# A change to a kernel

A Trainium2 kernel in raw Bass. Each change is traced through the code before it is run; then its result is given, and at the end why.

## The inputs

From the reference program:

~~~python
D_MODEL = 1024
BATCH = 1
SEQ = 1024
DEPTH = 1
GRID_W = 64
CTX_LEN = 256
N_FOURIER_GROUPS = 4
FOURIER_GROUP_W = 128
FOURIER_W = N_FOURIER_GROUPS * FOURIER_GROUP_W
N_HEADS = 8
QK_NOPE = 64
QK_ROPE = 32
HEAD_QK = QK_NOPE + QK_ROPE
V_DIM = 64
Q_LORA = 256
KV_LORA = 128
MLA_W = N_HEADS * V_DIM
N_BRANCH = 2
D_FF = 4 * D_MODEL
D_IN = FOURIER_W + Q_LORA + KV_LORA + QK_ROPE + N_BRANCH * D_MODEL
ROPE_THETA = 10000.0
Q_BLOCK = 128
EPS = 1e-6
DEPTH_2 = 2
N_MEM = 256
D_MAIN = D_MODEL
N_POOL_GROUPS = 4
POOL_WINDOWS = (2, 4, 8, 16)
POOL_GROUP = D_MAIN // N_POOL_GROUPS
FOX_HEADS = 16
FOX_HEAD_DIM = D_MAIN // FOX_HEADS
MEM_HEADS = 4
MEM_HEAD_DIM = 128
D_MEM = MEM_HEADS * MEM_HEAD_DIM
D_MIX = D_MAIN + D_MEM
D_IN_2 = 2 * D_MIX
N_A = DEPTH_2 // 2
N_B = DEPTH_2 - N_A
ALPHA = (2 * DEPTH_2) ** 0.25
BETA = (8 * DEPTH_2) ** -0.25
LN_EPS = 1e-5
_drawn_inputs = setup_inputs
def setup_inputs(seed=0):
    out = dict(first_inputs(seed))
    for name, value in second_inputs(seed + 1).items():
        if name != "x":
            out[name + "_2"] = value
    return out
def setup_inputs(seed=0):
    import zlib
    import numpy as np
    out = dict(_drawn_inputs(seed))
    spreads = {}
    factors = {'ctx': 8.0,
     'c_ctx': 6.529,
     'norm1_g': 7.826,
     'b_gate': 8.0,
     'q_norm_g': 8.0,
     'w_qb': 3.868,
     'kv_norm_g': 8.0,
     'q_gain': 8.0,
     'k_gain': 8.0,
     'mem_2': 3.037,
     'w_mem_kv_2': 2.868,
     'pool_scale_2': 3.3}
    for name, (base, spread) in spreads.items():
        noise = np.random.default_rng([zlib.crc32(name.encode()), seed]).standard_normal(out[name].shape)
        drawn = base * np.exp(spread * noise) if base else spread * noise
        out[name] = __import__('jax').numpy.asarray(drawn.astype(out[name].dtype))
    for name, factor in factors.items():
        out[name] = (out[name] * factor).astype(out[name].dtype)
    return out
~~~

## The kernel

This version passes the check below. Parts that the changes do not touch are left out, as marked.

~~~python
import math
from contextlib import ExitStack
import concourse.bass as bass
import numpy as np
from concourse import mybir
ALU = mybir.AluOpType
ACT = mybir.ActivationFunctionType
AXX = mybir.AxisListType.X
F = mybir.dt.float32
R = mybir.dt.float32r
P = 128
T = 1024
CTX = 256
KEYS = T + CTX
D = 1024
KT = D // P
HALF = 512
PW = 1024
NH, NOPE, ROPE, VD = 8, 64, 32, 64
QK = NOPE + ROPE
FW = 512
NG = 4
QL = 256
FF = 4 * D
FOX = 16
# ... lines 26 to 34 left out
for _name, _w in (("c", 8), ("cc", 8), ("ada_b", 48), ("n1", 8), ("n2", 8), ("b_gate", 16), ("qng", 2),
                  ("kvng", 1), ("qg", 1), ("kg", 1), ("ln_g", 16), ("ln_b", 16), ("pscale", 8), ("bf", 1)):
# ... lines 37 to 50 stand in the diff
         ("mem1", 7), ("out1", 8), ("mem2", 7), ("out2", 8))
# ... lines 52 to 57 left out
def kq_panel(h):
    return 0 if h == 0 else 2 + 3 * ((h - 1) // 2) + (0 if h % 2 else 2)
# ... lines 60 to 76 left out
        [("v", i) for i in range(5)])
# ... lines 78 to 83 stand in the diff
    return gate_place(t) + 1 + 2 * (t in (0, 1, 6, 7))
def tiles_by(n):
    return (STEP0 + STEPS * n) // 8
def stored_by(n):
    return sum(16 if PREP[m][0] == "v" else 32 for m in range(n % 2, n + 1, 2))
# ... lines 89 to 91 left out
POOL_TILES = [("u", 0, 0), ("u", 0, 1), ("gate", 0, 0), ("gate", 0, 1)]
# ... lines 93 to 106 left out
def build(nc, d, out, upto=99, dbg=None):
    ctx = ExitStack()
    with ctx:
# ... lines 110 to 116 left out
        ident = sb("ident", [P, P])
# ... lines 118 to 121 left out
        stat = sb("stat", [P, 16])
# ... lines 123 to 137 left out
        tmp, mrow, tmpr = [], [], []
# ... lines 139 to 145 left out
        def at(name, kb, shape, dt=F):
            n = 4
            for s in shape[1:]:
                n *= s
            assert kb * 1024 + n <= ZONE, (name, kb, n)
            return nc.alloc_sbuf_tensor_at(name, shape, dt, offset=zbase + int(kb * 1024))
        Hhi, Hlo = at("Hhi", 0, [P, KT, T], R), at("Hlo", 32, [P, KT, T], R)
# ... lines 153 to 164 left out
        Fhi, Flo = at("Fhi", 90, [P, KT, FW], R), at("Flo", 106, [P, KT, FW], R)
# ... lines 166 to 169 left out
        QN, QR = (rsr, at("QN_lo", 156, [P, T], R)), (at("QR_hi", 86, [P, HALF], R), at("QR_lo", 88, [P, HALF], R))
        KV = (rsr, tmpr[1])
# ... lines 172 to 179 stand in the diff
        Va = [at(f"Va{j}", 104 + 5 * j, [P, 10, P], R) for j in range(2)]
        keyB = [(acc[:, 0:T], acc[:, T:KEYS]), (rs[:, 0:T], at("keyB1", 158, [P, CTX])[:, :])]
        qrate = at("qrate", 159, [P, KT, NH])
        o32 = [at(f"o32{j}", 114 + 4 * j, [P, T]) for j in range(2)]
        At = [at("At_hi", 0, [P, NG, T], R), at("At_lo", 16, [P, NG, T], R)]
        sg = [[rs[:, 0:T], acc[:, 0:T]], [at(f"sg{j}", 64 + 4 * j, [P, T])[:, :] for j in range(2)]]
        mm1, mm2 = at("mm1", 80, [P, T]), at("mm2", 84, [P, T])
        Yhi, Ylo = at("Yhi", 96, [P, KT, T], R), at("Ylo", 128, [P, KT, T], R)
# ... lines 188 to 193 left out
        PMhi, PMlo = at("PMhi", 8, [P, 2, T], R), at("PMlo", 16, [P, 2, T], R)
        Y32 = at("Y32", 48, [P, MT, T])
# ... lines 196 to 201 stand in the diff
        maskc = tmp[1][:, KEYS - P:KEYS]
        maskr = mrow[1]
        VS = [at(f"VS{n}", 48 * n, [P, 8, KT, P], R) for n in range(2)]
        Q1, K1, K2, Vx = ([at(f"{x}{j}", 16 - 16 * j + o, shape, R) for j in range(2)] for x, o, shape in (
# ... lines 206 to 218 left out
        ps = ctx.enter_context(nc.psum_tensor("ps", [P, 8 * HALF], F))
        G = [ps[:, 0:1024], ps[:, 1024:2048]]
        def scratch(name, *shape):
            return nc.dram_tensor(name, shape, F, kind="Internal").ap()
        mk_d = scratch("mk_d", 2, 2, P, MH, CTX)
        mv_d = scratch("mv_d", 2, 2, P, 2, HALF)
        gate_d = scratch("gate_d", 16, P, T)
        qn_d, qr_d = scratch("qn_d", 2, 4, P, T), scratch("qr_d", 2, 2, P, T)
        kn_d, kr_d = scratch("kn_d", 2, 4, P, KEYS), scratch("kr_d", 2, ROPE, KEYS)
# ... lines 228 to 233 stand in the diff
            if name not in sems:
                sems[name] = ctx.enter_context(nc.semaphore(name))
            return sems[name]
        g_free = [S("g_free0"), S("g_free1")]
# ... lines 238 to 240 left out
        def evicted(eng, stage, tiles, i, t):
            if isinstance(i, int):
                t, i = t + tiles * i, 0
            n = T0[stage] + t
            eng.wait_ge(g_free[n % 2], n // 2 + 1 + (tiles // 2) * i + PRIMED["g_free"])
        def pair_of(stage, t):
            n = T0[stage] + t
            return G[n % 2], g_free[n % 2]
        def panels_done(eng, stage, per, i, j):
            eng.wait_ge(S("panel_done"), P0[stage] + per * i + j + 1)
        def pair(pe, stage, tiles, i, t):
            if isinstance(i, int):
                t, i = t + tiles * i, 0
            n = T0[stage] + t
            pe.wait_ge(g_free[n % 2], n // 2 + (tiles // 2) * i + PRIMED["g_free"])
            return G[n % 2]
        def whi_of(w, k):
            return w[:, k * HALF:(k + 1) * HALF]
        def pm_buf(g, t):
# ... lines 260 to 266 stand in the diff
            nc.tensor.matmul(o, wh, xl, start=False, stop=False)
            return nc.tensor.matmul(o, wl, xh, start=False, stop=stop)
# ... lines 269 to 273 left out
        def on(stage):
            return ORDER.index(stage) <= upto
        def sp_program(sp):
            def load_panel(stage, per, i, j):
                if isinstance(i, int):
                    j, i = j + per * i, 0
                n = P0[stage] + LEAD + j
                q = n + per * i
                sp.wait_ge(S("split"), q - 1)
                for to, of in placed(raw[n % 2], q) if isinstance(i, int) else [(raw[n % 2][:, :], d["w"][q + STREAM_GAP])]:
                    sp.dma_start(to, of).then_inc(S(f"loaded{n % 2}"), 16)
            def stream(q):
                if q < P0["gates"]:
                    return 16 + q
                if q < P0["mem"]:
# ... lines 289 to 294 stand in the diff
                g0 = 16 + p0
                if q < P0["dft"]:
# ... lines 297 to 365 left out
            if on("gates"):
# ... lines 367 to 377 left out
                def store_prep(n):
                    kind, x = PREP[n]
                    j = 1 - n % 2
                    done = S(f"pr_stored{n % 2}")
                    sp.wait_ge(S("pr_lo"), n + 1)
                    if kind == "v":
                        sp.dma_start(v_d[:, :, 2 * x:2 * x + 2, :], f32(vst[j][:, :, :, :])).then_inc(done, 16)
                        return
                    for m in range(2):
                        if kind == "kctx":
# ... lines 388 to 395 stand in the diff
                        load_panel("gates", 20, 0, j)
                    if t == 4:
                        sp.wait_ge(S("kr"), 6)
                        for n in range(2):
                            sp.dma_start(kr_d[n], f32(krs[n][NOPE:QK, :])).then_inc(S("kr_stored"), 16)
                    for n in range(len(PREP)):
# ... lines 402 to 407 stand in the diff
                def head_qk(h):
                    a, b = (64 * (h % 2), 64 * (h % 2) + 64), (32 * (h % 4), 32 * (h % 4) + 32)
                    for n in range(2):
                        sp.dma_start(f32(Qa[h % 2][n][0:NOPE, :]), qn_d[n, h // 2, a[0]:a[1], :]).then_inc(S(f"ml_qk{h % 2}"), 16)
                        sp.dma_start(f32(Qa[h % 2][n][NOPE:QK, :]), qr_d[n, h // 4, b[0]:b[1], :]).then_inc(S(f"ml_qk{h % 2}"), 16)
                        sp.dma_start(f32(Ka[h % 2][n][0:NOPE, :]), kn_d[n, h // 2, a[0]:a[1], :]).then_inc(S(f"ml_qk{h % 2}"), 16)
                        if h < 2:
                            sp.dma_start(f32(Ka[h % 2][n][NOPE:QK, :]), kr_d[n]).then_inc(S(f"ml_qk{h % 2}"), 16)
                def head_rates(h):
# ... lines 417 to 437 stand in the diff
                    sp.wait_ge(S("ml_s"), 8 * (h + 1))
                    head_qk(h + 2)
# ... lines 440 to 506 left out
            if on("forget"):
# ... lines 508 to 519 left out
                sp.dma_start(v2_d[1], f32(VS[1][:, :, :, :])).then_inc(S("fx_vst"), 16)
                sp.wait_ge(S("cum_stored"), 16)
            if on("fox"):
                def head_values(h):
# ... lines 524 to 530 stand in the diff
                    sp.dma_start(ncB[:, :], cum_d[h:h + 1, :].to_broadcast([P, T])).then_inc(S("fx_nc"), 16)
# ... lines 532 to 558 left out
            if dbg is not None:
# ... lines 560 to 566 stand in the diff
                b = n % 2
                gp.wait_ge(S(f"loaded{b}"), 16 * (n // 2 + 1 + twice(n) + (per // 2) * i))
                if n >= 2:
                    gp.wait_ge(S("panel_done"), q - 1)
                nc.gpsimd.tensor_tensor(whi[b][:, 0:w], raw[b][:, 0:w], onesf[:, 0:1].to_broadcast([P, w]), ALU.mult).then_inc(S("split_hi"), 1)
                gp.wait_ge(S("split_hi"), q + 1)
                nc.gpsimd.tensor_tensor(wlo[b][:, 0:w], raw[b][:, 0:w], f32(whi[b][:, 0:w]), ALU.subtract).then_inc(S("split"), 1)
            def splits(stage, per, count, i=0):
                for j in range(count):
                    split(P0[stage] + SPLIT_LEAD + j, i, per)
# ... lines 577 to 582 left out
            if on("gates"):
# ... lines 584 to 594 left out
                gp.wait_ge(S("norm_sum"), 3)
                gp.wait_ge(S("pr_s"), 4)
                for x in range(2):
                    c = slice(HALF * x, HALF * x + HALF)
                    split_apart(10 + x, HALF, KV[0][:, c], KV[1][:, c])
# ... lines 600 to 608 stand in the diff
            if on("pool"):
                splits("pool", 0, 21)
# ... lines 611 to 618 left out
        def pe_program(pe):
            def panel(stage, per, i, j):
                if isinstance(i, int):
                    j, i = j + per * i, 0
                n = P0[stage] + j
                pe.wait_ge(S("split"), n + per * i + 1)
                return whi[n % 2], wlo[n % 2]
            def done(last, panels=1):
                last.then_inc(S("panel_done"), panels)
            def blocks(o, wh, wl, xh, xl, ks, first, last, k0=0, w=T, off=0, ready=None):
                for n, b in enumerate(ks):
                    c = off + P * b
                    if ready is not None:
                        ready(k0 + n)
                    for h in range(0, w, HALF):
                        e = min(h + HALF, w)
                        st, sp_ = first and n == 0, last and n == len(ks) - 1
                        ins = mm3(o[:, h:e], wh[:, c:c + P], wl[:, c:c + P], xh[:, k0 + n, h:e], xl[:, k0 + n, h:e], st, sp_)
                return ins
# ... lines 638 to 708 left out
                        tile("lat", 4, 0, t, 4, t, Hhi, Hlo)
# ... lines 710 to 716 left out
            if on("f"):
                for n in range(4):
                    wh, wl = panel("f", 4, 0, n)
                    for tt in range(KT):
                        if n == 0:
                            if tt in (0, 2):
                                pe.wait_ge(g_free[tt // 2], (T0["lat"] + 4) // 2 + PRIMED["g_free"])
                            if tt == 4:
# ... lines 725 to 732 stand in the diff
            if on("gates"):
                def gate_tiles():
                    for t in range(16):
                        wh, wl = panel("gates", 20, 0, gate_place(t))
# ... lines 737 to 831 left out
                for n in range(len(PREP)):
                    if n == 13:
                        pe.wait_ge(S("rates"), 7)
                        nc.tensor.transpose(ps[0:NH * 10, 6 * HALF:6 * HALF + P], krate[:, :, :].rearrange("p h t -> p (h t)"), ident[:, :]).then_inc(S("rates"), 1)
                    head_tile(n)
                    fill(STEPS)
                    if n < SQUARES:
# ... lines 839 to 882 stand in the diff
                                pe.wait_ge(S("ml_out"), 3 * ((t - 4) // 2) + 3)
                        k = [x[0:QK, c0:c1] for x in Ka[h % 2]]
                        last = mm3(ps[:, o * HALF:o * HALF + c1 - c0], q[0], q[1], k[0], k[1], True, True)
                    last.then_inc(S("ml_s"), 1)
                def flips(t):
                    pe.wait_ge(S("ml_e"), t + 1)
                    for g in range(3):
                        if t:
                            pe.wait_ge(S("ml_lo"), 3 * (t - 1) + g + 1)
                        for x, kt in enumerate(keys_of(g)):
                            c = (5 + g) * HALF + P * x
                            last = nc.tensor.transpose(ps[:, c:c + P], tmp[t % 2][:, P * kt:P * kt + P], ident[:, :])
                        last.then_inc(S("ml_t"), 1)
# ... lines 896 to 902 stand in the diff
                    for kt in range(10):
# ... lines 904 to 923 left out
# ... lines 924 to 939 stand in the diff
                        if j == 0:
                            pe.wait_ge(S("y_lo"), 8 + PRIMED["y_lo"])
                        tile("wout", 2, i, j, 2, j, Yhi, Ylo)
            if on("mem"):
                def memory_keys(l, hd):
                    wh, wl = panel("mem", 16, 0, 8 * l + hd)
                    o = pair(pe, "mem", 8, 0, 4 * l + hd)
                    done(blocks(o, wh, wl, Mhi, Mlo, range(KT), True, True, w=CTX))
                def memory_values(l):
                    if l:
                        pe.wait_ge(S("mv"), 2 * l)
                    for n in range(4):
                        wh, wl = panel("mem", 16, 0, 8 * l + 4 + n)
# ... lines 953 to 975 left out
                        tile("mlp", 16, i, t, 16, t, Hb[0], Hb[1], ready=(lambda k: pe.wait_ge(S("ap_lo"), 16 + k + 1)) if t == 0 else None)
                    for t in range(8):
                        tile("mlp", 16, i, 8 + t, 16, 8 + t, Uhi, Ulo,
                             ready=(lambda k: pe.wait_ge(S("u_lo"), 8 * i + k + 1)) if t == 0 else None)
# ... lines 980 to 1141 left out
            if on("fox"):
# ... lines 1143 to 1205 left out
                def values(h, p):
                    n = 2 * p + 1
# ... lines 1208 to 1214 stand in the diff
                        c0 = P if kt == n else 0
# ... lines 1216 to 1263 left out
        def apply_dve(dve, s, n, src, w, lo, hi, row, c0=0, beside=None):
# ... lines 1265 to 1280 left out
        def apply_act(act, s, n, w, hi, scale, shift, c0=0, beside=None, before=None):
# ... lines 1282 to 1298 left out
        def act_program(act):
            def copy(dst, src, sem, func=ACT.Copy, **kw):
                nc.scalar.activation(dst, src, func, **kw).then_inc(sem, 1)
# ... lines 1302 to 1363 left out
            if on("gates"):
# ... lines 1365 to 1415 left out
                act.wait_ge(S("rope_loaded"), 224)
                for n in range(len(PREP)):
                    for t in range(tiles_by(n - 1) if n else 4, tiles_by(n)):
                        gate(t)
                    if n == SQUARES:
# ... lines 1421 to 1426 stand in the diff
                    head_tile(n)
# ... lines 1428 to 1443 stand in the diff
                def flip_hi(t):
# ... lines 1445 to 1473 left out
                other_half(4 * NH - 1)
# ... lines 1475 to 1484 stand in the diff
                with act.Fori(0, 4) as i:
# ... lines 1486 to 1733 left out
        def dve_program(dve):
            def sub(lo, x, hi, sem):
                nc.vector.tensor_tensor(lo, x, f32(hi), ALU.subtract).then_inc(sem, 1)
            def tt(o, a, b, op, sem):
                nc.vector.tensor_tensor(o, a, b, op).then_inc(sem, 1)
# ... lines 1739 to 1741 left out
                for sem in ([S(name)] if name != "g_free" else [S(f"{name}{b}") for b in range(2)]):
# ... lines 1743 to 1829 left out
                nc.vector.tensor_scalar(lat_ms[:, :, 0], ps[:, c0 + 10:c0 + 18], QK * EPS / QL, QK * EPS * EPS, ALU.mult, ALU.add).then_inc(S("aside"), 1)
                nc.vector.tensor_scalar(kr_ms[:, 0, :], ps[:, c0 + 18:c0 + 28], 1.0 / QK, EPS, ALU.mult, ALU.add).then_inc(S("aside"), 1)
# ... lines 1832 to 1854 left out
            if on("gates"):
# ... lines 1856 to 1881 left out
                def rates():
# ... lines 1883 to 1885 left out
                    nc.vector.scalar_tensor_tensor(qrate[:, :, :], ps[:, b + 64:b + 128].rearrange("p (t h) -> p t h", h=NH), 1.0,
                                                   lat_ms[:, :, :].to_broadcast([P, KT, NH]), ALU.mult, ALU.add).then_inc(S("rates"), 1)
                    nc.vector.scalar_tensor_tensor(krate[:, :, :], ps[:, 7 * HALF + 32:7 * HALF + 112].rearrange("p (t h) -> p h t", h=NH), 1.0 / QK,
                                                   kr_ms[:, :, :].to_broadcast([P, NH, 10]), ALU.mult, ALU.add).then_inc(S("rates"), 1)
                    dve.wait_ge(S("rates"), 1)
                    tt(qrate[:, :, :], ps[:, b:b + 64].rearrange("p (t h) -> p t h", h=NH), qrate[:, :, :], ALU.add, S("rates"))
# ... lines 1892 to 1910 stand in the diff
                    col_ = neg_max[:, 8 * (h % 2) + qt:8 * (h % 2) + qt + 1]
# ... lines 1912 to 1964 left out
                add(4 * NH - 1)
# ... lines 1966 to 1984 stand in the diff
# ... lines 1985 to 1987 left out
                with dve.Fori(0, 4) as i:
                    for j in range(2):
                        panels_done(dve, "wout", 2, i, j)
                        g, free = pair_of("wout", j)
# ... lines 1992 to 2098 left out
                    nc.vector.tensor_scalar(neg_max[:, x:x + 2], top, -SCALE["mem"], None, ALU.mult).then_inc(S("mem_max"), 1)
# ... lines 2100 to 2373 left out
    gates = _tiles(w_in[:, 928:])
# ... lines 2375 to 2383 left out
    cos, sin = np.cos(ang).astype(np.float32), np.sin(ang).astype(np.float32)
# ... lines 2385 to 2421 left out
    row, colu = (n // 64).astype(np.float32), (n % 64).astype(np.float32)
    ar, ac = row[:, None] * freqs, colu[:, None] * freqs
    ang = np.concatenate([ar, ar, ac, ac], axis=1).T.astype(np.float32)
    cos, sin = np.ones((QK, KEYS), np.float32), np.zeros((QK, KEYS), np.float32)
# ... lines 2426 to 2433 left out
    cos, sin = _rope()
# ... lines 2435 to 2454 left out
~~~

## The check

Each version is built for the chip and then run in the instruction-level simulator with its race detector on. The run must end, and the outputs must be finite and agree with the reference within bounds. A version can fail by a data race, a semaphore race, a deadlock, NaN or inf, wrong values, a read of memory that it has not written, or a refusal by the build. The simulator fills memory that was never written with NaN and refuses most reads of bytes that still belong to an earlier tile. The race detector takes semaphore waits and drains, with what follows from them, as order. Queue order serves between TensorE's matmuls and transposes, except in the row-tile case below; on another engine it does not order a compute instruction's write after an earlier compute instruction's read, whatever the distance. It also counts as data races, when nothing orders them, two engines on one PSUM bank and 32-partition quadrant, reads included; two matmuls from different row tiles of one tiling mode into one bank and quadrant; and two Pool instructions in which different Q7 cores both read or both write the same 16 partitions, the cores being counted from each operand's start partition. A wait on an engine's compute instruction covers its earlier compute instructions. Most reads of SBUF or PSUM bytes last written under another tensor's name are refused, padding included.

## Change 1, to the kernel above

~~~diff
--- before.py
+++ after.py
@@ -37,14 +37,14 @@
     COLS[_name] = _n
     _n += _w
 NCOLS = _n
-PANELS = (("lat", 4), ("f", 4), ("gates", 20), ("dft", 20), ("merge", 8), ("wout", 8),
+PANELS = (("lat", 4), ("f", 4), ("gates", 20), ("dft", 8), ("merge", 8), ("wout", 8),
           ("mem", 16), ("mlp", 64), ("pool", 21), ("mem1", 7), ("out1", 12), ("foxv", 4), ("forget", 1), ("foxw", 4), ("fox", 25), ("mem2", 7), ("out2", 12))
 P0 = {}
 _n = 0
 for _name, _w in PANELS:
     P0[_name] = _n
     _n += _w
-STREAM_GAP = 13
+STREAM_GAP = 25
 NP = _n + STREAM_GAP
 NPAN = dict(PANELS)
 TILES = (("lat", 4), ("gates", 16), ("merge", 16), ("wout", 8), ("mem", 8), ("mlp", 64), ("pool", 25),
@@ -78,6 +78,18 @@
 SQUARES = 11
 SUMS, ROWS, COLUMNS, STEP0, STEPS = 10, 22, 30, 42, 5
 ROWS_MADE, COLUMNS_MADE = (1, 3, 4, 7), (2, 5, 6, 8)
+DFT_AT = 57
+WAVES = ("C", "S", "C", "S", "C", "S", "C", "S")
+DFT_ORDER = (("P", 0), ("P", 1), ("P", 2), ("P", 3), ("C", 0), ("P", 4), ("P", 5), ("S", 0), ("P", 6), ("P", 7),
+             ("C", 1), ("S", 1), ("C", 2), ("S", 2), ("C", 3), ("S", 3))
+P_BANK = (4, 5, 6, 7, 0, 1, 0, 1)
+HIGH = ("d", "p0", "p1", "p2", "p3", "p4", "p5", "p6", "p7", "w64", "y10", "y11", "row", "e0", "e1", "y20", "y21", "c", "ce0", "ce1") + tuple(f"f{t}" for t in range(8))
+LOW = ("d", "zw", "m0", "m1", "m2", "p0", "p1", "p2", "ze", "p3", "p4", "p5", "p6", "p7", "w64", "wm", "wp", "y10", "y11", "e", "y20", "y21", "c", "ce") + tuple(f"{x}{t}" for t in range(8) for x in "nsg")
+ROWS64 = 63 * 16
+def made_high(name):
+    return HIGH.index(name) + 1
+def made_low(name):
+    return LOW.index(name) + 1
 def gate_place(t):
     return t + 2 * (t >= 2) + 2 * (t >= 8)
 def gate_panels(t):
@@ -172,8 +184,12 @@
         krs = [at("kr_hi", 64, [P, KEYS], R), at("kr_lo", 69, [P, KEYS], R)]
         stg = [[at(f"stg{j}{n}", (64, 74)[j] + 4 * n, [P, T], R) for n in range(2)] for j in range(2)]
         vst = [at(f"vst{j}", (64, 74)[j], [P, NH, 2, P], R) for j in range(2)]
-        ABhi, ABlo = at("ABhi", 0, [P, NG, 2, HALF], R), at("ABlo", 16, [P, NG, 2, HALF], R)
-        Fm = [at("Fm_hi", 32, [P, NG, T], R), at("Fm_lo", 48, [P, NG, T], R)]
+        Draw, Dhi, Dlo = at("Draw", 86, [P, P + 2]), at("Dhi", 87, [P, P + 2], R), at("Dlo", 88, [P, P], R)
+        Phi, Plo = at("Phi", 0, [P, KT, FW], R), at("Plo", 16, [P, KT, FW], R)
+        Y1, Y2 = ([at(f"{x}_{n}", o + 4 * m, [P, 2, HALF], R) for m, n in enumerate(("hi", "lo"))] for x, o in (("Y1", 32), ("Y2", 40)))
+        Wa, Wb, Wm = at("Wa", 48, [P, 8, 2, P]), at("Wb", 64, [P, 8, 2, P]), at("Wm", 72, [P, 8, 2, P])
+        W64, E64, Y1c = at("W64", 56, [P, T], R), at("E64", 60, [P, HALF + 2], R), at("Y1c", 63, [P, 2, 2], R)
+        p2c = [at(f"p2c{j}", 88 + 2 * j, [P, HALF]) for j in range(2)]
         Qa, Ka = ([[at(f"{x}{j}{n}", 122 + 18 * j + o + w * n, [P, 1024 * w // 4], R) for n in range(2)] for j in range(2)] for x, o, w in (
             ("Qa", 0, 4), ("Ka", 8, 5)))
         Ea = [[at(f"Ea{j}{n}", 64 + 20 * j + 10 * n, [P, 10, CTX], R) for n in range(2)] for j in range(2)]
@@ -196,6 +212,9 @@
         Qm = [[at(f"Qm{j}{n}", 24 + 8 * j + 4 * n, [P, T], R) for n in range(2)] for j in range(2)]
         Km = [[at(f"Km{j}{n}", 44 - 4 * j + n, [P, CTX], R) for n in range(2)] for j in range(2)]
         Vm = [[at(f"Vm{j}{n}", 46 - 4 * j + n, [P, 2, P], R) for n in range(2)] for j in range(2)]
+        w64 = tmp[1][0:96, 0:T]
+        row = tmp[0][0:1, 0:HALF]
+        keep = stat[:, 14:15]
         Em = [tmp[0][:, HALF * b:HALF * b + HALF].rearrange("p (q k) -> p q k", q=2) for b in range(2)]
         ETm = [[x[:, HALF * n:HALF * n + HALF].rearrange("p (k c) -> p k c", k=2) for n in range(2)] for x in (accr, tmpr[1])]
         SGm = rs[:, 0:T]
@@ -228,6 +247,7 @@
         rate_d = scratch("rate_d", NH, KEYS)
         v_d = scratch("v_d", P, NH, 10, P)
         cum_d = scratch("cum_d", FOX, T)
+        wr_d, wf_d = scratch("wr_d", NOPE, 8, NG, P), scratch("wf_d", 8, P, 4, P)
         v2_d = scratch("v2_d", 2, P, 8, KT, P)
         sems = {}
         def S(name):
@@ -260,7 +280,7 @@
             return pa[1]
         def pool_count(g, t, s):
             return g * (g + 1) + t * (g + 1) + s + 1
-        PRIMED = {"mk_stored": 1, "mv_stored": 1, "fm_lo": 1, "ab_lo": 1, "y_lo": 1, "n2_acc": 1, "g_free": 1}
+        PRIMED = {"mk_stored": 1, "mv_stored": 1, "y_lo": 1, "n2_acc": 1, "g_free": 1}
         PV = ps[:, 4 * HALF:6 * HALF]
         def mm3(o, wh, wl, xh, xl, start, stop):
             nc.tensor.matmul(o, wh, xh, start=start, stop=False)
@@ -289,6 +309,13 @@
                     return 16 + STREAM_GAP + q
                 return STREAM_GAP + q if q >= P0["mlp"] else q - P0["mem"]
             def placed(buf, q):
+                if P0["dft"] <= q < P0["merge"]:
+                    n = q - P0["dft"]
+                    return [(buf[:, :], d["w"][DFT_AT + n // 2 + (4 if WAVES[n] == "S" else 0)])]
+                if P0["merge"] <= q < P0["wout"]:
+                    t = q - P0["merge"]
+                    return [(buf[:, 0:HALF], wf_d[t].rearrange("p b c -> p (b c)")),
+                            (buf[:, HALF:PW], d["w"][16 + STREAM_GAP + q][:, HALF:PW])]
                 p0 = P0["gates"]
                 if q < p0:
                     return [(buf[:, :], d["w"][stream(q)])]
@@ -388,8 +415,14 @@
                             sp.dma_start(kn_d[m].rearrange("i p c -> p i c")[:, :, T:KEYS], f32(stg[j][m][:, :]).rearrange("p (i c) -> p i c", c=CTX)).then_inc(done, 16)
                         else:
                             sp.dma_start({"q": qn_d, "rope": qr_d, "k": kn_d}[kind][m, x][:, 0:T], f32(stg[j][m][:, :])).then_inc(done, 16)
+                fourier = d["w"][16 + STREAM_GAP + P0["merge"]:16 + STREAM_GAP + P0["wout"]]
+                def turned_row(u):
+                    sp.dma_start(wr_d[u].rearrange("t g c -> t (g c)"), fourier[:, P - u, 0:HALF]).then_inc(S("wf_moved"), 16)
                 for t in range(16):
                     store_gate(t)
+                    for u in range(4 * t, 4 * t + 4):
+                        if u:
+                            turned_row(u)
                     if t == 3:
                         rope_tables()
                     for j in {1: (1, 2, 3), 7: (9, 10, 11)}.get(t, (gate_place(t),)):
@@ -402,6 +435,11 @@
                         if (STEP0 + STEPS * n - 4) // 8 == t:
                             store_prep(n)
                     if t == 13:
+                        sp.wait_ge(S("pr_s"), 6)
+                        sp.wait_ge(S("rope_loaded"), 224)
+                        sp.dma_start(Draw[:, 0:65], d["w"][DFT_AT + 8][:, 0:65]).then_inc(S("rope_loaded"), 16)
+                        sp.dma_start(Draw[:, 65:P], d["w"][DFT_AT + 9][:, 1:64]).then_inc(S("rope_loaded"), 16)
+                        sp.dma_start(Draw[:, P:P + 2], d["w"][DFT_AT + 10][:, 0:2]).then_inc(S("rope_loaded"), 16)
                         sp.wait_ge(S("rates"), 9)
                         sp.dma_start(rate_d.rearrange("h (t p) -> (h t) p", p=P), krows[0:NH * 10, :]).then_inc(S("rate_stored"), 16)
             if on("mla"):
@@ -417,21 +455,37 @@
                     for b, c in zip(keyB[h % 2], (slice(0, T), slice(T, KEYS))):
                         sp.dma_start(b, rate_d[h:h + 1, c].to_broadcast([P, c.stop - c.start])).then_inc(S(f"ml_qk{h % 2}"), 16)
                 def head_v(h):
-                    sp.dma_start(f32(Va[h % 2][:, :, :]), v_d[:, h]).then_inc(S(f"ml_v{h % 2}"), 16)
+                    sp.dma_start(f32(Va[h % 2][:, :, :]), v_d[:, h]).then_inc(S(f"head_v{h % 2}"), 16)
             if on("dft"):
-                for h in range(2):
-                    for j in range(10):
-                        load_panel("dft", 10, h, j)
-                    if h == 0 and on("mla"):
-                        for n in (14, 15):
-                            sp.wait_ge(S(f"pr_stored{n % 2}"), stored_by(n))
-                        sp.wait_ge(S("kr_stored"), 32)
-                        sp.wait_ge(S("rate_stored"), 16)
-                        for x in range(2):
-                            head_qk(x)
-                            head_rates(x)
+                for n in (14, 15):
+                    sp.wait_ge(S(f"pr_stored{n % 2}"), stored_by(n))
+                sp.wait_ge(S("kr_stored"), 32)
+                sp.wait_ge(S("rate_stored"), 16)
+                sp.wait_ge(S("wf_moved"), ROWS64)
+                sp.wait_ge(S("panel_done"), P0["dft"])
+                for s_ in range(2):
+                    r = slice(NOPE * s_, NOPE * s_ + NOPE)
+                    for b in range(2):
+                        g = 2 * b + s_
+                        sp.dma_start(Wa[r, :, b, :], fourier[:, 0:NOPE, P * g:P * g + P].rearrange("t u c -> u t c")).then_inc(S("wf_moved"), 16)
+                        sp.dma_start(Wb[NOPE * s_ + 1:NOPE * s_ + NOPE, :, b, :], wr_d[1:NOPE, :, g]).then_inc(S("wf_moved"), 16)
+                sp.wait_ge(S("dft_lo"), made_low("zw"))
+                for r in (0, 32, 64):
+                    sp.dma_start(tmp[1][r:r + 4, 0:T].rearrange("g (t c) -> g t c", c=P),
+                                 fourier[:, NOPE, 0:HALF].rearrange("t (g c) -> g t c", c=P)).then_inc(S("wf_moved"), 16)
+                if on("mla"):
+                    for x in range(2):
+                        head_qk(x)
+                        head_rates(x)
+                for j in range(8):
+                    if j == 4:
+                        sp.wait_ge(S("dft_lo"), made_low("wp"))
+                        sp.dma_start(wf_d[:, :, 0:2, :].rearrange("t p b c -> p t b c"), Wa[:, :, :, :]).then_inc(S("wf_moved"), 16)
+                        sp.dma_start(wf_d[:, :, 2:4, :].rearrange("t p b c -> p t b c"), Wm[:, :, :, :]).then_inc(S("wf_moved"), 16)
+                        sp.wait_ge(S("wf_moved"), ROWS64 + 16 * 13)
+                    load_panel("dft", 8, 0, j)
             if on("mla"):
-                sp.wait_ge(S("panel_done"), P0["dft"] + 20)
+                sp.wait_ge(S("dft_s"), 8)
                 head_v(0)
                 head_v(1)
                 for h in range(NH - 2):
@@ -524,7 +578,7 @@
                     sp.wait_ge(S("fx_vst"), 16 * (h // 8 + 1))
                     if h >= 2:
                         sp.wait_ge(S("fx_out"), 12 * (h - 1) - 2)
-                    sp.dma_start(f32(Vx[h % 2][:, :, :]), v2_d[h // 8][:, h % 8]).then_inc(S(f"fx_v{h % 2}"), 16)
+                    sp.dma_start(f32(Vx[h % 2][:, :, :]), v2_d[h // 8][:, h % 8]).then_inc(S(f"head_v{h % 2}"), 16)
                 def head_decay(h):
                     if h:
                         sp.wait_ge(S("fx_x"), CHUNKS * h)
@@ -560,7 +614,7 @@
                 dbg(sp, S, at)
         def pool_program(gp):
             def twice(n):
-                two = [P0["gates"] + 2, P0["gates"] + 3] + [P0["fox"] + kq_panel(h) for h in range(FOX)]
+                two = [P0["gates"] + 2, P0["gates"] + 3] + list(range(P0["merge"], P0["wout"])) + [P0["fox"] + kq_panel(h) for h in range(FOX)]
                 return sum(1 for m in two if m <= n and (m - n) % 2 == 0)
             def split(n, i=0, per=0, w=PW):
                 q = n + per * i
@@ -600,9 +654,10 @@
                 for j in range(12, 22):
                     split(P0["gates"] + j)
             if on("dft"):
-                with gp.Fori(0, 2) as i:
-                    splits("dft", 10, 10, i)
-            for stage, per, n in (("merge", 2, 4), ("wout", 2, 4), ("mem", 8, 2), ("mlp", 16, 4)):
+                splits("dft", 0, 8)
+            if on("merge"):
+                splits("merge", 0, 8)
+            for stage, per, n in (("wout", 2, 4), ("mem", 8, 2), ("mlp", 16, 4)):
                 if on(stage):
                     with gp.Fori(0, n) as i:
                         splits(stage, per, per, i)
@@ -725,8 +780,8 @@
                                 pe.wait_ge(S("lat_ctx"), 2)
                         for k in range(2):
                             kt = 2 * n + k
-                            last = mm3(ps[:, tt * HALF:(tt + 1) * HALF], Hhi[:, kt, tt * P:tt * P + P], Hlo[:, kt, tt * P:tt * P + P],
-                                       whi_of(wh, k), whi_of(wl, k), kt == 0, kt == 7)
+                            w, c = slice(HALF * k + P * (tt // 2), HALF * k + P * (tt // 2) + P), slice(HALF * (tt % 2), HALF * (tt % 2) + HALF)
+                            last = mm3(ps[:, tt * HALF:(tt + 1) * HALF], wh[:, w], wl[:, w], Hhi[:, kt, c], Hlo[:, kt, c], kt == 0, kt == 7)
                         if n == 3 and tt < 7:
                             last.then_inc(S("rows_full"), 1)
                     done(last)
@@ -839,44 +894,66 @@
                         square_sums(n)
                 fill(128)
             if on("dft"):
-                for t in (14, 15):
-                    evicted(pe, "gates", 16, 0, t)
+                def channels(t):
+                    b = P_BANK[t] * HALF
+                    if t == 4:
+                        for x in (14, 15):
+                            evicted(pe, "gates", 16, 0, x)
+                    if t >= 6:
+                        pe.wait_ge(S("dft_lo"), made_low(f"p{t - 2}"))
+                    for g in range(NG):
+                        o = ps[:, b:b + HALF].rearrange("p (x g c) -> p g x c", x=2, g=NG)[:, g]
+                        f = (2 * g + t // 4, slice(P * (t % 4), P * (t % 4) + P))
+                        w = [x[:, 0:P].rearrange("p (x c) -> p x c", x=2) for x in (Dhi, Dlo)]
+                        last = mm3(o, Fhi[:, f[0], f[1]], Flo[:, f[0], f[1]], w[0], w[1], True, True)
+                    last.then_inc(S("dft_s"), 1)
+                def cosines(n):
+                    wh, wl = panel("dft", 8, 0, 2 * n)
+                    pe.wait_ge(S("dft_lo"), made_low(f"p{max(2 * n + 1, 3)}"))
+                    for m in range(3):
+                        o = ps[:, (4 + m) * HALF:(5 + m) * HALF] if m < 2 else ps[0:4, 6 * HALF:7 * HALF]
+                        c = slice(P * m, P * m + P) if m < 2 else slice(256, FW, 64)
+                        for k in range(2):
+                            kt = 2 * n + k
+                            last = mm3(o, Phi[:, kt, c], Plo[:, kt, c], whi_of(wh, k), whi_of(wl, k), kt == 0, kt == 7)
+                    for k in range(2):
+                        for x in (Phi, Plo):
+                            kt = 2 * n + k
+                            last = nc.tensor.matmul(ps[0:1, 7 * HALF:8 * HALF], Dhi[:, P:P + 1], x[:, kt, :], start=kt == 0 and x is Phi, stop=kt == 7 and x is Plo)
+                    done(last)
+                def sines(n):
+                    wh, wl = panel("dft", 8, 0, 2 * n + 1)
+                    for b in range(2):
+                        for k in range(2):
+                            kt, c = 2 * n + k, slice(256 + P * b, 256 + P * b + P)
+                            last = mm3(ps[:, (2 + b) * HALF:(3 + b) * HALF], Phi[:, kt, c], Plo[:, kt, c], whi_of(wh, k), whi_of(wl, k), kt == 0, kt == 7)
+                    done(last)
                 pe.wait_ge(S("pr_lo"), len(PREP))
                 pe.wait_ge(S("rates"), 9)
-                for h in range(2):
-                    for part in range(2):
-                        for n in range(4):
-                            wh, wl = panel("dft", 10, h, 4 * part + n)
-                            if n == 0:
-                                pe.wait_ge(S("fm_lo"), 4 * h + PRIMED["fm_lo"])
-                                pe.wait_ge(S("ab_lo"), 8 * h + PRIMED["ab_lo"])
-                            for g in range(NG):
-                                for k in range(2):
-                                    kt = 2 * n + k
-                                    last = mm3(ps[:, (4 * part + g) * HALF:(4 * part + g + 1) * HALF], Fhi[:, kt, P * g:P * g + P],
-                                               Flo[:, kt, P * g:P * g + P], whi_of(wh, k), whi_of(wl, k), kt == 0, kt == 7)
-                            done(last)
-                    for part in range(2):
-                        wh, wl = panel("dft", 10, h, 8 + part)
-                        for g in range(NG):
-                            pe.wait_ge(S("ab_lo"), 8 * h + (4 if part == 0 else 5 + g) + PRIMED["ab_lo"])
-                            last = mm3(ps[:, g * HALF:(g + 1) * HALF], wh[:, 0:P], wl[:, 0:P], ABhi[:, g, part, :], ABlo[:, g, part, :],
-                                       part == 0, part == 1)
-                        done(last)
+                pe.wait_ge(S("dft_hi"), made_high("d"))
+                pe.wait_ge(S("dft_lo"), made_low("d"))
+                for kind, n in DFT_ORDER:
+                    {"P": channels, "C": cosines, "S": sines}[kind](n)
+                pe.wait_ge(S("dft_hi"), made_high("row"))
+                for b in range(2):
+                    nc.tensor.transpose(ps[:, 7 * HALF + b:7 * HALF + b + 1], row[:, P * b:P * b + P], ident[0:1, 0:1])
+                nc.tensor.transpose(ps[0:4, 7 * HALF + 2:7 * HALF + 3], row[:, 256:FW:64], ident[0:1, 0:1]).then_inc(S("dft_s"), 1)
             if on("mla"):
-                pe.wait_ge(S("fm_lo"), 8 + PRIMED["fm_lo"])
-                pe.wait_ge(S("ab_lo"), 16 + PRIMED["ab_lo"])
                 pe.wait_ge(S("consts"), 32)
                 def scores(t):
                     h, qt = t // 8, t % 8
                     if qt == 0:
                         pe.wait_ge(S(f"ml_qk{h % 2}"), 128 * (h // 2) + 160)
+                    if t == 1:
+                        pe.wait_ge(S("dft_lo"), made_low("ce"))
                     if t >= 2:
                         pe.wait_ge(S("ml_x"), 2 * (t - 1))
                     q = [x[0:QK, P * qt:P * qt + P] for x in Qa[h % 2]]
                     for c0, c1, o in ((0, HALF, 2 * (t % 2)), (HALF, T, 2 * (t % 2) + 1), (T, KEYS, 4)):
                         if c0 == 0 and qt == 4 and h:
                             pe.wait_ge(S("ml_inv"), 3 * h)
+                        if c0 == T and not t:
+                            pe.wait_ge(S("dft_lo"), made_low("y10"))
                         if c0 == T and t:
                             pe.wait_ge(S("ml_x"), 2 * (t - 1) + 1)
                             if t >= 4:
@@ -896,7 +973,7 @@
                 def values(u):
                     h, p = u // 4, u % 4
                     if p == 0:
-                        pe.wait_ge(S(f"ml_v{h % 2}"), 16 * (h // 2) + 16)
+                        pe.wait_ge(S(f"head_v{h % 2}"), 16 * (h // 2) + 16)
                     pe.wait_ge(S("ml_lo"), 3 * (2 * u + 2))
                     pe.wait_ge(S("ml_x"), 2 * min(2 * u + 3, SLOTS - 1) + 1)
                     o = ps[:, 4 * HALF + CTX:5 * HALF]
@@ -924,16 +1001,31 @@
                 values(4 * NH - 1)
                 inverse_rows(NH - 1, SLOTS, 2)
             if on("merge"):
+                def fourier_part(t):
+                    wh, wl = panel("merge", 8, 0, t)
+                    o = pair(pe, "merge", 16, 0, 2 * t)
+                    last64 = W64[0:96, P * t:P * t + P]
+                    for b in range(2):
+                        w = slice(P * b, P * b + P)
+                        mm3(o[:, 0:HALF], wh[:, w], wl[:, w], Y1[0][:, b, :], Y1[1][:, b, :], b == 0, False)
+                    nc.tensor.matmul(o[:, 0:HALF], last64, E64[0:96, 0:HALF], start=False, stop=True)
+                    for b in range(2):
+                        w = slice(256 + P * b, 256 + P * b + P)
+                        mm3(o[:, HALF:T], wh[:, w], wl[:, w], Y2[0][:, b, :], Y2[1][:, b, :], b == 0, b == 1)
+                    c = 7 * HALF + 2 * t
+                    for b in range(2):
+                        w = slice(P * b, P * b + P)
+                        for n, x in enumerate((wh, wl)):
+                            nc.tensor.matmul(ps[:, c:c + 2], x[:, w], Y1c[:, b, :], start=b == 0 and n == 0, stop=False)
+                    nc.tensor.matmul(ps[:, c:c + 2], last64, E64[0:96, HALF:HALF + 2], start=False, stop=True).then_inc(S("dft_s"), 1)
                 pe.wait_ge(S("ml_x"), 2 * SLOTS)
-                with pe.Fori(0, 4) as i:
-                    for j in range(2):
-                        wh, wl = panel("merge", 2, i, j)
-                        for n, X in enumerate((Fm, At)):
-                            o = pair(pe, "merge", 4, i, 2 * j + n)
-                            if j == 0 and n == 1:
-                                pe.wait_ge(S("ml_at"), 8)
-                            last = blocks(o, wh, wl, X[0], X[1], range(4 * n, 4 * n + 4), True, True)
-                        done(last)
+                for t in range(8):
+                    fourier_part(t)
+                    wh, wl = panel("merge", 8, 0, t)
+                    o = pair(pe, "merge", 16, 0, 2 * t + 1)
+                    if t == 0:
+                        pe.wait_ge(S("ml_at"), 8)
+                    done(blocks(o, wh, wl, At[0], At[1], range(4, 8), True, True))
             if on("wout"):
                 with pe.Fori(0, 4) as i:
                     for j in range(2):
@@ -1208,7 +1300,7 @@
                     E = ET[p % 2]
                     pe.wait_ge(S("fx_lo"), CHUNKS * h + first_chunk(n) + chunks_of(n))
                     if p == 0:
-                        pe.wait_ge(S(f"fx_v{h % 2}"), 16 * (h // 2) + 16)
+                        pe.wait_ge(S(f"head_v{h % 2}"), 8 * NH + 16 * (h // 2) + 16)
                     if h or p:
                         pe.wait_ge(S("fx_out"), 3 * (4 * h + p))
                     for kt in range(n + 1):
@@ -1421,6 +1513,9 @@
                         act.wait_ge(S("rates"), 3)
                         copy(qrate[:, :, :], qrate[:, :, :], S("rates"), ACT.Sqrt)
                         copy(krate[:, :, :], krate[:, :, :], S("rates"), ACT.Sqrt)
+                    if n == 14:
+                        act.wait_ge(S("rope_loaded"), 224 + 48)
+                        copy(Dhi[:, :], Draw[:, :], S("dft_hi"))
                     if n == 13:
                         act.wait_ge(S("rates"), 8)
                         copy(krows[0:NH * 10, :], ps[0:NH * 10, 6 * HALF:6 * HALF + P], S("rates"))
@@ -1428,16 +1523,27 @@
                 for t in range(tiles_by(len(PREP) - 1), 16):
                     gate(t)
             if on("dft"):
-                for h in range(2):
-                    for part in range(2):
-                        panels_done(act, "dft", 10, h, 4 * part + 3)
-                        for g in range(NG):
-                            copy(ABhi[:, g, part, :], ps[:, (4 * part + g) * HALF:(4 * part + g + 1) * HALF], S("dft_hi"))
-                    panels_done(act, "dft", 10, h, 9)
-                    for g in range(NG):
-                        copy(Fm[0][:, g, h * HALF:h * HALF + HALF], ps[:, g * HALF:(g + 1) * HALF], S("dft_hi"))
+                for t in range(KT):
+                    act.wait_ge(S("dft_s"), t + 1)
+                    copy(Phi[:, t, :], ps[:, P_BANK[t] * HALF:(P_BANK[t] + 1) * HALF], S("dft_hi"))
+                act.wait_ge(S("wf_moved"), ROWS64 + 16 * 11)
+                copy(W64[0:96, :], w64, S("dft_hi"))
+                panels_done(act, "dft", 8, 0, 6)
+                for b in range(2):
+                    copy(Y1[0][:, b, :], ps[:, (4 + b) * HALF:(5 + b) * HALF], S("dft_hi"))
+                copy(row, ps[0:1, 7 * HALF:8 * HALF], S("dft_hi"))
+                act.wait_ge(S("dft_lo"), made_low("ze"))
+                for r in (0, 32):
+                    copy(E64[r:r + 4, 0:HALF], ps[0:4, 6 * HALF:7 * HALF], S("dft_hi"))
+                panels_done(act, "dft", 8, 0, 7)
+                for b in range(2):
+                    copy(Y2[0][:, b, :], ps[:, (2 + b) * HALF:(3 + b) * HALF], S("dft_hi"))
+                act.wait_ge(S("dft_s"), 9)
+                copy(Y1c[:, :, 0:1], ps[:, 7 * HALF:7 * HALF + 2].rearrange("p (b x) -> p b x", x=1), S("dft_hi"))
+                for r in (0, 32):
+                    copy(E64[r:r + 4, HALF:HALF + 1], ps[0:4, 7 * HALF + 2:7 * HALF + 3], S("dft_hi"))
             if on("mla"):
-                act.wait_ge(S("fm_lo"), 8 + PRIMED["fm_lo"])
+                act.wait_ge(S("wf_moved"), ROWS64 + 16 * 13)
                 act.wait_ge(S("consts"), 32)
                 copy(identr[:, :], ident[:, :], S("identr"))
                 copy(onesr[:, :], onesf[:, :], S("identr"))
@@ -1475,10 +1581,15 @@
                 pair_hi(3)
             if on("merge"):
                 act.wait_ge(S("ml_at"), 8)
-                with act.Fori(0, 4) as i:
-                    for j in range(2):
-                        act.wait_ge(S("y_full"), 2 * i + j + 1)
-                        copy(Yhi[:, 2 * i + j, :], mm1[:, :], S("y_hi"))
+                for t in range(9):
+                    if t < 8:
+                        act.wait_ge(S("dft_s"), t + 10)
+                        if t >= 2:
+                            act.wait_ge(S("y_full"), t - 1)
+                        copy(p2c[t % 2][:, :], pair_of("merge", 2 * t)[0][:, HALF:T], S("dft_hi"))
+                    if t:
+                        act.wait_ge(S("y_full"), t)
+                        copy(Yhi[:, t - 1, :], mm1[:, :], S("y_hi"))
             if on("wout"):
                 act.wait_ge(S("inputs_loaded"), 32)
                 copy(Mhi[:, :, :], Mraw[:, :, :], S("memt"))
@@ -1892,19 +2003,47 @@
                     dve.wait_ge(S("rates"), 5)
                     for r_ in (qrate, krate):
                         nc.vector.reciprocal(r_[:, :, :], r_[:, :, :]).then_inc(S("rates"), 1)
+                def channel_constants():
+                    dve.wait_ge(S("dft_hi"), made_high("d"))
+                    sub(Dlo[:, :], Draw[:, 0:P], Dhi[:, 0:P], S("dft_lo"))
+                    nc.vector.memset(w64, 0.0).then_inc(S("dft_lo"), 1)
+                    nc.vector.memset(keep, 1.0).then_inc(S("dft_lo"), 1)
+                    dve.wait_ge(S("dft_lo"), made_low("m0"))
+                    for r in (0, NOPE):
+                        nc.vector.memset(keep[r:r + 1, :], 0.0).then_inc(S("dft_lo"), 1)
                 for n in range(len(PREP)):
                     if n == SQUARES:
                         rates()
+                    if n == 15:
+                        channel_constants()
                     head_tile(n)
             if on("dft"):
-                for h in range(2):
-                    for part in range(2):
-                        for g in range(NG):
-                            dve.wait_ge(S("dft_hi"), 12 * h + 4 * part + g + 1)
-                            sub(ABlo[:, g, part, :], ps[:, (4 * part + g) * HALF:(4 * part + g + 1) * HALF], ABhi[:, g, part, :], S("ab_lo"))
-                    for g in range(NG):
-                        dve.wait_ge(S("dft_hi"), 12 * h + 8 + g + 1)
-                        sub(Fm[1][:, g, h * HALF:h * HALF + HALF], ps[:, g * HALF:(g + 1) * HALF], Fm[0][:, g, h * HALF:h * HALF + HALF], S("fm_lo"))
+                for t in range(KT):
+                    dve.wait_ge(S("dft_hi"), made_high(f"p{t}"))
+                    sub(Plo[:, t, :], ps[:, P_BANK[t] * HALF:(P_BANK[t] + 1) * HALF], Phi[:, t, :], S("dft_lo"))
+                    if t == 2:
+                        nc.vector.memset(f32(E64[0:96, :]), 0.0).then_inc(S("dft_lo"), 1)
+                dve.wait_ge(S("dft_hi"), made_high("w64"))
+                sub(W64[32:64, :], tmp[1][32:64, 0:T], W64[32:64, :], S("dft_lo"))
+                dve.wait_ge(S("dft_lo"), made_low("m2"))
+                flat = lambda x: x[:, :, :, :].rearrange("p t b c -> p (t b c)")
+                for r in (0, NOPE):
+                    nc.vector.memset(flat(Wb)[r:r + 1, :], 0.0).then_inc(S("aside"), 1)
+                dve.wait_ge(S("wf_moved"), ROWS64 + 16 * 11)
+                nc.vector.scalar_tensor_tensor(flat(Wm), flat(Wa), keep, flat(Wb), ALU.mult, ALU.subtract).then_inc(S("dft_lo"), 1)
+                dve.wait_ge(S("dft_lo"), made_low("wm"))
+                tt(flat(Wa), flat(Wa), flat(Wb), ALU.add, S("dft_lo"))
+                for b in range(2):
+                    dve.wait_ge(S("dft_hi"), made_high(f"y1{b}"))
+                    sub(Y1[1][:, b, :], ps[:, (4 + b) * HALF:(5 + b) * HALF], Y1[0][:, b, :], S("dft_lo"))
+                dve.wait_ge(S("dft_hi"), made_high("e1"))
+                sub(E64[64:68, 0:HALF], ps[0:4, 6 * HALF:7 * HALF], E64[0:4, 0:HALF], S("dft_lo"))
+                for b in range(2):
+                    dve.wait_ge(S("dft_hi"), made_high(f"y2{b}"))
+                    sub(Y2[1][:, b, :], ps[:, (2 + b) * HALF:(3 + b) * HALF], Y2[0][:, b, :], S("dft_lo"))
+                dve.wait_ge(S("dft_hi"), made_high("ce1"))
+                sub(Y1c[:, :, 1:2], ps[:, 7 * HALF:7 * HALF + 2].rearrange("p (b x) -> p b x", x=1), Y1c[:, :, 0:1], S("dft_lo"))
+                sub(E64[64:68, HALF:HALF + 1], ps[0:4, 7 * HALF + 2:7 * HALF + 3], E64[0:4, HALF:HALF + 1], S("dft_lo"))
             if on("mla"):
                 def row_max(t):
                     h, qt = t // 8, t % 8
@@ -1966,19 +2105,27 @@
                 product(NH - 1, 2)
                 pair_lo(3)
             if on("merge"):
-                with dve.Fori(0, 4) as i:
-                    for j in range(2):
-                        panels_done(dve, "merge", 2, i, j)
-                        dve.wait_ge(S(f"sg_loaded{j}"), 32 * i + 32)
-                        dve.wait_ge(S("y_lo"), 2 * i + j + PRIMED["y_lo"])
-                        for n, o in enumerate((mm1, mm2)):
-                            g, free = pair_of("merge", 2 * j + n)
-                            tt(o[:, :], g, sg[j][n], ALU.mult, free)
-                        for n in range(2):
-                            evicted(dve, "merge", 4, i, 2 * j + n)
-                        tt(mm1[:, :], mm1[:, :], mm2[:, :], ALU.add, S("y_full"))
-                        dve.wait_ge(S("y_hi"), 2 * i + j + 1)
-                        sub(Ylo[:, 2 * i + j, :], mm1[:, :], Yhi[:, 2 * i + j, :], S("y_lo"))
+                for t in range(8):
+                    f, free = pair_of("merge", 2 * t)
+                    c = 7 * HALF + 2 * t
+                    dve.wait_ge(S("dft_s"), t + 10)
+                    dve.wait_ge(S("y_lo"), t + PRIMED["y_lo"])
+                    nc.vector.tensor_reduce(mm1[:, HALF:HALF + 1], ps[:, c:c + 2], AXX, ALU.add).then_inc(S("dft_lo"), 1)
+                    dve.wait_ge(S("dft_hi"), made_high(f"f{t}"))
+                    tt(mm1[:, 0:HALF], f[:, 0:HALF], p2c[t % 2][:, :], ALU.add, S("dft_lo"))
+                    tt(mm1[:, T - 1:HALF:-1], f[:, 1:HALF], p2c[t % 2][:, 1:HALF], ALU.subtract, free)
+                    dve.wait_ge(S(f"sg_loaded{t % 2}"), 32 * (t // 2) + 32)
+                    evicted(dve, "merge", 16, 0, 2 * t)
+                    dve.wait_ge(S("dft_lo"), made_low(f"s{t}"))
+                    tt(mm1[:, :], mm1[:, :], sg[t % 2][0], ALU.mult, S("dft_lo"))
+                    panels_done(dve, "merge", 8, 0, t)
+                    g, free = pair_of("merge", 2 * t + 1)
+                    tt(mm2[:, :], g, sg[t % 2][1], ALU.mult, free)
+                    evicted(dve, "merge", 16, 0, 2 * t + 1)
+                    dve.wait_ge(S("dft_lo"), made_low(f"g{t}"))
+                    tt(mm1[:, :], mm1[:, :], mm2[:, :], ALU.add, S("y_full"))
+                    dve.wait_ge(S("y_hi"), t + 1)
+                    sub(Ylo[:, t, :], mm1[:, :], Yhi[:, t, :], S("y_lo"))
             if on("wout"):
                 dve.wait_ge(S("memt"), 1)
                 sub(Mlo[:, :, :], Mraw[:, :, :], Mhi[:, :, :], S("memt"))
~~~

### Trace

1. The diff in order.
 - Constants: "dft" goes from 20 to 8 panels, STREAM_GAP from 13 to 25; HIGH/LOW name the increments of dft_hi and dft_lo.
 - Buffers: ABhi/ABlo and Fm go; Draw/Dhi/Dlo (86-88 KB), Phi/Plo (0-32), Y1/Y2 (32-48), Wa/Wb/Wm (48-80), W64, E64, Y1c and p2c come; `w64` is in tmp[1], `row` in tmp[0], `keep` in stat.
 - PRIMED loses fm_lo and ab_lo.
 - SP: `placed` for dft and merge, wr_d/wf_d moves, Draw loads, ml_v and fx_v merged into head_v.
 - Pool: `twice` gains the merge panels.
 - PE: "f" is transposed, dft rewritten, merge rewritten.
 - ACT and DVE: the matching evictions.

2. Stream count. The old sum used 20 + 13; the new one uses 8 + 25, both 33. Panels after dft keep index q + STREAM_GAP (P0 falls by 12, the gap rises by 12). `d["w"][16 + STREAM_GAP + q]` for merge equals its old number. DFT_AT = 57 = 16+4+4+20+13, the old first dft panel. Indices 57..60 and 61..64 give C and S, and 65, 66, 67 give the D matrices. These lie in the old stream of 20 and close.

3. Zone overlaps, in KB. Phi is 8·512·4 = 16 KB, at 0-16; Plo is 16-32. Y1_hi 32-36, Y1_lo 36-40, Y2 40-48. Wa is 8·2·128·4 = 8 KB, at 48-56; W64 56-60; E64 is 514·4 = 2056 B, 60-62.01; Y1c is at 63; Wb 64-72; Wm 72-80. Draw is 130·4 = 520 B; Dhi at 87; Dlo at 88 is 512 B. p2c is 88-90 and 90-92. QR_hi at 86 is [P, HALF], 2 KB, so 86-88, and QR_lo is 88-90. Draw is loaded after `pr_s` 6 at t == 13; the PREP lines deciding whether QR is then dead are left out.
 p2c1 at 90-92 covers Fhi (90-106), whose last reads are in `channels`; `dft_s` reaching t + 10 follows them. sg[1] is at 64-72 and mm1/mm2 at 80-88, over Wb. The sg load lines are not printed.

4. Count of dft_lo against LOW. channel_constants gives d, zw, m0, m1, m2 = 5. Then p0, p1, p2, ze, p3..p7 = 14. w64 = 15, wm = 16, wp = 17, y10, y11 = 19, e = 20, y20, y21 = 22, c = 23, ce = 24. The merge gives n, s, g per t. This agrees with LOW.
 dft_hi: d, p0..p7 = 9, w64 = 10, y10, y11, row, e0, e1 = 15, y20, y21 = 17, c, ce0, ce1 = 20, f0... It agrees with HIGH.

5. Count of wf_moved. `turned_row` for u = 1..63 gives 63·16 = ROWS64. For Wa/Wb there are 2·2·2 = 8 DMAs, and three for w64, so 11. ACT waits ROWS64 + 176, the full total. The two wf_d stores come at j == 4. Can they be issued before ACT's or DVE's wait on 11 passes, so that different increments meet it? The stores wait on `dft_lo` made_low("wp"), which follows DVE's wait on 11. ACT's wait on 11 stands before `copy(W64...)`, and DVE waits on dft_hi "w64" before wm. Both close. The 13 total closes likewise.

6. Deadlock around j == 4. SP sends panels 4..7 (`j` = 0..3) and then waits on wp. DFT_ORDER puts P6 and P7 before C1, whose panel is 2. C0 and S0 use panels 0 and 1. load_panel loads P0 + LEAD + j, so the panels sent ahead do not hold up the P tiles. Wb is memset before wm. C1, S1 need panels 2 and 3. No cycle.

7. The two memsets of Wb: rows 0 and 64 of `flat(Wb)` with `.then_inc(S("aside"), 1)`. DMAs fill Wb rows NOPE·s+1 upwards, disjoint from rows 0 and 64. The next DVE instruction waits wf_moved and reads Wb, including rows 0 and 64. Does anything order the memset's write before that read? Its only wait is on `wf_moved`, whose DMAs depend on dft_lo "zw" and not on these memsets. Then `scalar_tensor_tensor(flat(Wm), flat(Wa), keep, flat(Wb), ...)`.
 The Trainium skill's vector page says the DRAIN does not make a same-engine read after write safe; a semaphore is one of the cures it names. The check counts waits and drains as order, and says queue order on another engine does not order "a write after an earlier read". That clause speaks of write after read; for a read after write the kernel waits on itself elsewhere (`made_low("m2")` before the `scalar_tensor_tensor` that reads `keep`, `made_low(f"s{t}")` before `tt(mm1...)`). Here the memsets are not waited on. Queue order alone would have to serve.

8. Is there a covering wait further on or in between? ACT and DMA do not wait on `aside` here. The sub on W64 is earlier. `dve.wait_ge(S("dft_lo"), made_low("m2"))` stands before the memsets. Between memset r = 64 and the scalar_tensor_tensor lies only the wf_moved wait. The reader covers partitions 0..127, rows 0 and 64 included. Nothing printed orders them.

9. Other in-place neighbours. `sub(W64[32:64, :], tmp[1][32:64, 0:T], W64[32:64, :])` waits on dft_hi w64. Operands start at partition 32 on both sides. `sub(E64[64:68], ps[0:4], E64[0:4])` has one PSUM and one SBUF input; the start partitions 64 and 0 are legal. `memset(keep[r:r+1])` starts at 0 and 64, after m0. The memset of f32(E64) is plain.

10. PSUM banks. P tiles 0..3 use banks 4..7 and 4, 5 use banks 0, 1. C0 writes banks 4-7 after p3; S uses banks 2, 3; P6 and P7 reuse 0 and 1 after p4 and p5. The gates tiles 14 and 15 are awaited at t == 4, before banks 0-3 are used. `row` goes from bank 7 after panel C3, while S3 works in banks 2, 3. The transposes into bank 7 wait for `row`.
 In the merge, bank 7 holds columns 2t. DVE reads it with tensor_reduce after dft_s t + 10, while PE's fourier_part(t+1) writes bank 7, columns 2(t+1). `pair(pe, "merge", 16, 0, 2t+2)` waits g_free of buffer 0, given by `tt(..., free)` on DVE after the tensor_reduce of t. The increment covers earlier DVE instructions, so this closes.
 ACT reads G's half 1 (bank 1) and DVE reads half 0: separate banks.

11. The mm1 reversed write `mm1[:, T - 1:HALF:-1]` covers 1023..513, 511 elements, matching `f[:, 1:HALF]`. Column 512 comes from the reduce. "n" precedes "s", and made_low("s0") with `evicted` covers all three.

12. Weighing. Counts, banks and placement hold. The riskiest remaining place is the Wb memset on rows 0 and 64 read by the scalar_tensor_tensor with only the unrelated wf_moved wait between: a DVE write followed by a DVE read with no order on any schedule except the queue. The skill calls that unsafe, and the code elsewhere puts a self-wait there. The forecast is a data race; should the detector let that pair through, the unseen QR and sg lines would be next.

Verdict before the run: it fails with a data race (chance of passing: 35 in 100).

### Result

The version deadlocked.

~~~text
DeadlockException: Deadlock detected!
simulate(): machine quiescent with 55 timeline(s) still parked — deadlock:
  core 0 I-1367: parked on SemWait { wait: SyncWait { sync_type: semaphore, id: 129, ant_name: Some("panel_done"), wait_mode: sem_ge_imm, wait_value: Some(27), wait_reg: None }, receive_overhead_ns: 35 }
  core 0 I-17164: parked on SemWait { wait: SyncWait { sync_type: semaphore, id: 120, ant_name: Some("rope_loaded"), wait_mode: sem_ge_imm, wait_value: Some(272), wait_reg: None }, receive_overhead_ns: 8 }
  core 0 I-20331: parked on SemWait { wait: SyncWait { sync_type: semaphore, id: 222, ant_name: Some("pr_hi"), wait_mode: sem_ge_imm, wait_value: Some(19), wait_reg: None }, receive_overhead_ns: 7 }
[cut]
~~~

## Trying a fix

The printed part of the message, which is cut, has ACT parked on `rope_loaded` 272 = 224 + 48, its wait at n == 14. The other two lines are likely DVE in `head_tile(14)` (`pr_hi` 19) and Pool at q = 28 (`panel_done` 27). The three Draw loads that lift 224 to 272 stand on SP after the `store_prep` loop of t == 13. There (42 + 5·14 - 4)//8 = 13, so `store_prep(14)` comes first and waits for `pr_lo` 15. That needs DVE's low part of tile 14, hence ACT's high part, behind the new wait: a ring. A repair can let ACT finish tile 14 first. Waiting at n == 15 does so, still serves `channel_constants`, and keeps the loads' later place over QR.

~~~diff
--- before.py
+++ after.py
@@ -1514,5 +1514,5 @@
                         copy(qrate[:, :, :], qrate[:, :, :], S("rates"), ACT.Sqrt)
                         copy(krate[:, :, :], krate[:, :, :], S("rates"), ACT.Sqrt)
-                    if n == 14:
+                    if n == 15:
                         act.wait_ge(S("rope_loaded"), 224 + 48)
                         copy(Dhi[:, :], Draw[:, :], S("dft_hi"))
~~~

ACT now makes tile 14, DVE answers with `pr_lo` 15, SP stores it and loads Draw, and ACT at n == 15 copies Dhi before DVE's n == 15 waits for it. No count changes. The left-out head_tile lines could hold a further dependence. The larger risk lies behind the deadlock: the Wb memsets of trace step 7 have no wait before their read, and the dft and merge phases have not yet run, so a race there may show. Chance of passing: 58 in 100.

The patched version failed with a data race.

~~~text
RaceCondition: Single-core race (core 0)
WRITE(tmp1) without proper synchronization with prior op READ(tmpr1_59) which is PE instruction #1498, but this WRITE is only synchronized with PE instructions through #1463.
Prior Instruction I-3864 :  PE Matmult out=[dt.float32@ps_set+2560:[[4096, 128], [1, 512]]] in=[dt.float32r@tmpr1_59_set+512:[[1024, 128], [1, 512]], dt.float32r@kvhi_88_set+1152:[[1280, 128], [1, 128]]] start_tensor_calc=False stop_tensor_calc=False tile_size=(128, 128) tile_position=(0, 0) 
Current Instruction I-20335 : DVE Memset out=[dt.float32@tmp1_set:[[1280, 96], [1, 1024]]] mode=Const constant=0  update:S[dft_lo]++1
~~~

### A second try, on top of the first

The run shows the deadlock gone and a race that it hid. DVE's memset of `w64`, `tmp[1][0:96, 0:T]`, meets PE's read of `tmpr1`. That is `KV[1]`, the low half of the kv weights, which the closing v tiles still multiply. PE #1498 reads it, while DVE is ordered only after #1463. `channel_constants` runs at n == 15 before `head_tile(15)`, so the last tile's matmuls are not awaited. A repair can put the memset after that tile. Calling the constants after the loop does so: DVE has then waited for the tile's high part, hence for PE, and dft_lo keeps its order. Step 7's Wb rows have the same want of a wait: cleared before the W64 subtraction, they are covered by a wait for its count.

~~~diff
--- before.py
+++ after.py
@@ -2015,7 +2015,6 @@
                     if n == SQUARES:
                         rates()
-                    if n == 15:
-                        channel_constants()
                     head_tile(n)
+                channel_constants()
             if on("dft"):
                 for t in range(KT):
@@ -2025,9 +2024,9 @@
                         nc.vector.memset(f32(E64[0:96, :]), 0.0).then_inc(S("dft_lo"), 1)
                 dve.wait_ge(S("dft_hi"), made_high("w64"))
-                sub(W64[32:64, :], tmp[1][32:64, 0:T], W64[32:64, :], S("dft_lo"))
-                dve.wait_ge(S("dft_lo"), made_low("m2"))
                 flat = lambda x: x[:, :, :, :].rearrange("p t b c -> p (t b c)")
                 for r in (0, NOPE):
                     nc.vector.memset(flat(Wb)[r:r + 1, :], 0.0).then_inc(S("aside"), 1)
+                sub(W64[32:64, :], tmp[1][32:64, 0:T], W64[32:64, :], S("dft_lo"))
+                dve.wait_ge(S("dft_lo"), made_low("w64"))
                 dve.wait_ge(S("wf_moved"), ROWS64 + 16 * 11)
                 nc.vector.scalar_tensor_tensor(flat(Wm), flat(Wa), keep, flat(Wb), ALU.mult, ALU.subtract).then_inc(S("dft_lo"), 1)
~~~

DVE's wait inside `head_tile(15)` should cover PE's last read of `tmpr1`, and the new dft_lo wait covers both Wb memsets as well as m2. No count changes: d, zw, m0 to m2 still come first, and w64 is still the fifteenth. No ring arises, since nothing in tile 15 waits for dft_lo. What remains is the untested dft and merge code and the left-out lines of tmp[0], sg and the mla buffers, where a further race may stand. Chance of passing: 62 in 100.

The patched version passed the check.

The pass confirms both edits together: the second run had already shown the deadlock gone, and this one meets no race on tmp[1]. It does not isolate the Wb edit, and the patched version was not run on a chip. The patch cures both reported faults and keeps the change. It moves all of `channel_constants` behind the last tile, though the message names only the memset of `w64`. "low half of the kv weights" and DVE's wait "hence for PE" rest on left-out lines. So does the link in the first try from `pr_lo` 15 back to ACT's part of tile 14; the first patch moves only ACT's wait and its copy, and the run then got past that point.

## Why change 1 failed

The rule: an engine's stream stops at an unmet wait, so a load that stands behind that wait cannot be what meets it, directly or through other engines. Before the change ACT's printed wait on `rope_loaded`, for 224, stood before the tile loop.

The second fault: memory shared under two names must not be overwritten until a wait covers the other engine's last read.

A chip would hang too (not run). The Trainium skill's page on hangs names an unsatisfiable set of semaphore waits as a cause.

The trace in hindsight. Step 6 looked for a cycle around `j == 4` in the dft section and closed with "No cycle". Step 3 noted that Draw is loaded at t == 13 but asked only about memory. No step set ACT's new wait against SP's order in that pass.

Step 1 noted that `w64` is in tmp[1], and step 3 compared zone addresses. Neither set it against the printed `KV = (rsr, tmpr[1])`, so the time of the memset was not examined. Step 3 also put `mm1` and `mm2`, at 80-88 KB, over Wb. Wb is at 64-72; `mm2`, at 84-88, lies over Draw and Dhi. That slip did not decide a run. Step 12's "Counts, banks and placement hold" therefore said too much: the second run found that buffer still being read.

The verdict was right that the version fails but wrong about how: it forecast a data race, and the run deadlocked. The race that the second run then showed was on tmp[1], not the one forecast.

The pair of steps 7 and 8, Wb rows 0 and 64, was not reported in either failing run; both ended before DVE reached it. The patched version puts a wait behind those memsets, so whether the checker objects to the pair without it is not shown. By the rule that step 7 cites, such a read is unsafe.

To carry over. When a change adds a wait inside one engine's tile loop for a DMA issued inside another engine's loop, work out the issuing trip and list every wait that stands before the DMA in the issuing engine's stream. None may need, directly or through another engine, anything that the new wait holds back. When it also gives a buffer a new name, find the last accesses under the old name and a wait that covers them.
